# A change to a kernel

A Trainium2 kernel in raw Bass. Each change is traced through the code before it is run; then its result is given, and at the end why.

## The inputs

From the reference program:

~~~python
D_MODEL = 1024
BATCH = 1
SEQ = 512
DEPTH = 2
DEC_BATCH = 8
DEC_SEQ = 1
PAST_LEN = 4096
PAGE_SIZE = 128
N_AB = (DEPTH + 1) // 2
N_C = DEPTH // 2
EPS = 1e-6
D_A = D_MODEL // 2
CONV_W = 31
H_B = 4
D_BV = D_MODEL // 2
D_BK = D_BV // 2
DK_B = D_BK // H_B
DV_B = D_BV // H_B
GATE_RANK = 16
GATE_TAU = 16.0
GLA_CHUNK = 64
D_IN_AB = 2 * D_A + 2 * D_BK + 2 * D_BV + GATE_RANK
H_C = 16
D_NOPE = 64
D_ROPE = 32
D_V = 64
R_Q = 384
R_KV = 256
D_IN_C = R_Q + R_KV + D_ROPE
ROPE_BASE = 10000.0
MLA_SCALE = (D_NOPE + D_ROPE) ** -0.5
Q_BLOCK = 128
H_P = 8
N_KEYS = 128
N_EXPERTS = N_KEYS * N_KEYS
D_KEY = 256
D_HALF = D_KEY // 2
TOPK = 16
PEER_BLOCK = 128
kernel_name = 'hybrid_conv_gla_mla_peer_step'
~~~

The reference program's inputs, by name, type and shape:

~~~text
x_prompt: float32 [1, 512, 1024]
x_sample: float32 [8, 1, 1024]
cache_ckv: float32 [1, 320, 128, 256]
cache_kpe: float32 [1, 320, 128, 32]
state_conv: float32 [1, 8, 30, 512]
state_gla: float32 [1, 8, 4, 64, 128]
page_table: int32 [8, 32]
ab_norm: float32 [1, 1024]
ab_w_in: float32 [1, 1024, 2576]
conv_w: float32 [1, 31, 512]
conv_b: float32 [1, 512]
conv_ln_g: float32 [1, 512]
conv_ln_b: float32 [1, 512]
gla_w_gate: float32 [1, 16, 256]
gla_b_gate: float32 [1, 256]
gla_head_g: float32 [1, 128]
ab_w_out: float32 [1, 1024, 1024]
c_norm: float32 [1, 1024]
c_w_in: float32 [1, 1024, 672]
c_q_norm: float32 [1, 384]
c_kv_norm: float32 [1, 256]
c_w_q_b: float32 [1, 384, 1536]
c_w_uk: float32 [1, 256, 16, 64]
c_w_uv: float32 [1, 256, 16, 64]
c_w_out: float32 [1, 1024, 1024]
ffn_norm: float32 [2, 1024]
peer_w_q: float32 [2, 1024, 2048]
peer_keys: float32 [2, 8, 2, 128, 128]
peer_u: float32 [2, 16384, 1024]
peer_v: float32 [2, 16384, 1024]
final_norm: float32 [1024]
~~~

## The kernel

This version passes the check below. Parts that the changes do not touch are left out, as marked.

~~~python
from contextlib import ExitStack
import itertools
import numpy as np
import concourse.bass as bass
from concourse import mybir
F32 = mybir.dt.float32
I32 = mybir.dt.int32
U32 = mybir.dt.uint32
ALU = mybir.AluOpType
ACT = mybir.ActivationFunctionType
AX = mybir.AxisListType
D_MODEL, SEQ, DEC_BATCH, PAST_LEN, PAGE = 1024, 512, 8, 4096, 128
# ... lines 13 to 28 left out
NP = PAST_LEN // PAGE
# ... lines 30 to 35 left out
def signals(nc, ctx, prefix):
    made = []
    def done():
        nc.clear_and_free_semaphores(made)
        nc.all_engine_barrier()
    def sem(name):
        made.append(nc.alloc_semaphore(prefix + name))
        return made[-1]
    ctx.callback(done)
    return sem
# ... lines 46 to 48 left out
def even_layer(nc, w, out, ident, x_sb):
    with ExitStack() as ctx:
        def sb(name, shape, dt=F32):
            return ctx.enter_context(nc.sbuf_tensor("a_" + name, shape, dt))
        sem = signals(nc, ctx, "a_")
# ... lines 54 to 82 left out
        eps = sb("eps", [128, 1])
# ... lines 84 to 139 left out
        ident_in, norm_in, small_in, state_in = sem("ident_in"), sem("norm_in"), sem("small_in"), sem("state_in")
        gates_in, qk_in, glu_in, vr_in, masks_in, w_out_in = (sem(n) for n in ("gates_in", "qk_in", "glu_in", "vr_in", "masks_in", "w_out_in"))
        tail_out, gla_out = sem("tail_out"), sem("gla_out")
        eps_set, consts, attn_zero, r_gained, ubuf_ready, ubuf_mul = (sem(n) for n in ("eps_set", "consts", "attn_zero", "r_gained", "ubuf_ready", "ubuf_mul"))
        ms_act, ms_dve, root_ready, inv_ready, xs_act, xs_dve, xT_ps, xT_ready = (sem(n) for n in (
# ... lines 145 to 154 left out
        conv_ready, conv_smp, mean_ps, xc_ready, sq_ready, var_ps, lnroot_ready, ln_ready, conv_out = (sem(n) for n in (
            "conv_ready", "conv_smp", "mean_ps", "xc_ready", "sq_ready", "var_ps", "lnroot_ready", "ln_ready", "conv_out"))
        tail_ps, tail_ready, y_ps, y_used, ys_ps, ys_ready = (sem(n) for n in ("tail_ps", "tail_ready", "y_ps", "y_used", "ys_ps", "ys_ready"))
        N_SMALL = 6
        block = ctx.enter_context(nc.Block())
        @block.sync
        def _(sp):
# ... lines 162 to 190 left out
        def _(pool):
# ... lines 192 to 228 left out
        def _(act):
# ... lines 230 to 359 left out
        def _(dve):
# ... lines 361 to 444 left out
            done = {}
# ... lines 446 to 563 left out
        def _(pe):
# ... lines 565 to 724 left out
            def sample_turned():
                pe.wait_ge(smp_b, 1)
                nc.tensor.transpose(ps[3][:, 512:640], b_smp[:], ident[:]).then_inc(bT_ps, 1)
# ... lines 728 to 735 left out
            def variance(b):
                pe.wait_ge(sq_ready, b + 1)
# ... lines 738 to 754 left out
            def out_conv(t):
# ... lines 756 to 759 left out
                last.then_inc(y_ps, 1)
            def out_sample():
                pe.wait_ge(y_used, 1)
# ... lines 763 to 830 left out
RING = 8
# ... lines 832 to 834 left out
NW = NT * H_P
AHEAD = 2
PAIR = 2 * H_P
HEADS_IN = 2
NQ_HEADS = 2 * H_P
END_ORDER = (0, 1, 2, 3, NT)
PAIR_NORM = PAIR - AHEAD - 1
def peer_layer(nc, w, layer, ident, x_sb, smp, shared, out):
    last_layer = layer == 1
    SMP_AT = NW if last_layer else H_P
    SMP_ROUTE = NW - 1 if last_layer else H_P - AHEAD
    SMP_X, SMP_HEADS = NW - 4, NW - 3
    ROUND_AT = PAIR - AHEAD
    NM = NW if last_layer else NW + AHEAD
    NEXT_X = NW - 5
    BEFORE = (TOPK * NW + H_P) * layer
    SMP_ROUTE_NO = SMP_AT
    SMP_SLOT = TOPK * SMP_AT
    ENDS = (0, NT, 1, 2, 3) if layer == 0 else (0, 1, 2, 3, NT)
    END_SLOTS = tuple(itertools.accumulate(H_P if t == NT else TOPK * H_P for t in ENDS))
    with ExitStack() as ctx:
        def sb(name, shape, dt=F32):
# ... lines 857 to 863 stand in the diff
        gain = sb("gain", [128, D_MODEL])
        eps = sb("eps", [128, 1])
        iota16 = sb("iota16", [128, TOPK])
        spread = sb("spread", [DEC_BATCH, 128])
# ... lines 868 to 896 left out
        ids = sb("ids", [128, AHEAD + 1, TOPK], U32)
        gates = sb("gates", [128, AHEAD + 1, TOPK])
# ... lines 899 to 908 left out
        acc = psum("acc", [128, D_MODEL])
        q_banks = psum("q_banks", [128, 2, 512])
        turn = psum("turn", [128, 512])
# ... lines 912 to 918 stand in the diff
        rt, early, looked, routed, routed_early, rel_ready, ex_ready, ex_inverse, gates_ready, smp_step = (sem(n) for n in (
            "rt", "early", "looked", "routed", "routed_early", "rel_ready", "ex_ready", "ex_inverse", "gates_ready", "smp_step"))
        rows_in = shared.rows_in
        dotted, gelud, gated_ready, diag_ready, rows_used, acc_used = (sem(n) for n in ("dotted", "gelud", "gated_ready", "diag_ready", "rows_used", "acc_used"))
        end_set, end_in, end_sq, end_root, end_inv, y_ready, y_out = (sem(n) for n in ("end_set", "end_in", "end_sq", "end_root", "end_inv", "y_ready", "y_out"))
        R_STEPS = 18
        SMP_SUM_AT = 8 if last_layer else 5
# ... lines 926 to 948 stand in the diff
            return m + (m >= SMP_AT)
        def head_of(m):
            return H_P * (m // PAIR) + m % PAIR if m % PAIR < H_P else None
# ... lines 952 to 956 left out
        def with_sample(i):
            return layer == 0 and i < H_P
# ... lines 959 to 961 left out
        def buffer_of(t):
            return x_n[:, (t + NT * layer) % 3, :]
        def kept(m):
            return (m + NW * layer) % (AHEAD + 1)
        def hooked(n, g):
            return n >= ROUND_AT if layer == 0 else n < SMP_X
        @block.sync
        def _(sp):
            steps = itertools.chain(att["sync"](sp), smp_att["sync"](sp))
            def load_head(i):
                of = 1 if i >= NQ_HEADS else layer
                sp.dma_start(w_q[:, i % HEADS_IN], w["w_q_heads"][of, :, i % H_P]).then_inc(w_q_in[i % HEADS_IN], 16)
                sp.dma_start(keys[:, i % HEADS_IN].rearrange("p c n -> p (c n)"), w["keysT"][of][:, D_KEY * (i % H_P):D_KEY * (i % H_P) + D_KEY]).then_inc(w_q_in[i % HEADS_IN], 16)
            if layer == 0:
                sp.dma_start(gain[:], w["ffn_norm"][layer:layer + 1, :].to_broadcast([128, D_MODEL])).then_inc(gain_in, 16)
                load_head(0)
                sp.dma_start(iota16[:], w["iota16"]).then_inc(small_in, 16)
                load_head(1)
                sp.dma_start(spread[:], w["spread8"]).then_inc(small_in, 16)
                sp.dma_start(own_row[:], w["own_row"]).then_inc(small_in, 16)
                sp.dma_start(low_half[:], w["low_half"]).then_inc(small_in, 16)
# ... lines 983 to 992 stand in the diff
                        load_head(i + HEADS_IN)
                    if layer == 0 and n == PAIR and g == 0:
                        sp.wait_ge(xn_ready, NT)
                        sp.dma_start(gain[:], w["ffn_norm"][1:2, :].to_broadcast([128, D_MODEL])).then_inc(gain_in, 16)
                    if last_layer and n == SMP_X - 1 and g == 4:
                        sp.wait_ge(s_ps, score_no(NW - 1) + 1)
                        load_head(NQ_HEADS)
                        load_head(NQ_HEADS + 1)
                    if last_layer and n == SMP_X and g == 1:
                        sp.wait_ge(smp_att["done"], 1)
                        for h in range(HEADS_IN, H_P - 1):
                            w_dst, k_dst = smp_head(h)[0:2]
                            sp.dma_start(w_dst, w["w_q_heads"][layer, :, h]).then_inc(smp_w_in, 16)
                            sp.dma_start(k_dst.rearrange("p c n -> p (c n)"), w["keysT"][layer][:, D_KEY * h:D_KEY * h + D_KEY]).then_inc(smp_w_in, 16)
                    if last_layer and n == SMP_HEADS and g == 2:
                        sp.wait_ge(smp_s_ps, 1)
                        sp.dma_start(w_q[:, 0], w["w_q_heads"][layer, :, H_P - 1]).then_inc(w_q_in[0], 16)
                        sp.dma_start(keys[:, 0].rearrange("p c n -> p (c n)"), w["keysT"][layer][:, D_KEY * (H_P - 1):D_KEY * H_P]).then_inc(w_q_in[0], 16)
                    if n >= 0 and hooked(n, g):
                        next(steps, None)
            for _ in steps:
                pass
            if last_layer:
# ... lines 1016 to 1019 left out
                for e, t in enumerate(END_ORDER):
                    sp.wait_ge(y_ready, e + 1)
                    dst = out["y_prompt"][0, 128 * t:128 * t + 128, :] if t < NT else out["y_sample"][:, 0, :]
                    sp.dma_start(dst, x_sb[0:rows_of(t), t, :]).then_inc(y_out, 16)
                sp.wait_ge(y_out, 16 * len(END_ORDER))
        @block.gpsimd
        def _(pool):
            nc.gpsimd.memset(eps[:], EPS).then_inc(zeroed, 1)
            nc.gpsimd.memset(qT_smp[:], 0.0).then_inc(zeroed, 1)
            nc.gpsimd.memset(rstd[:], 1.0).then_inc(zeroed, 1)
            nc.gpsimd.memset(end_rstd[:], 1.0).then_inc(end_set, 1)
            if layer == 0:
                nc.gpsimd.memset(smp["cqT"][:], 0.0).then_inc(zeroed, 1)
                nc.gpsimd.memset(smp["self_m"][:], NEG_MASK).then_inc(zeroed, 1)
            else:
                nc.gpsimd.memset(xT[:, :, 256:288], 0.0).then_inc(zeroed, 1)
            def gather(slot, at, of=layer):
                if slot >= RING:
                    pool.wait_ge(rows_used, slot - RING + 1)
                nc.gpsimd.indirect_dma_start(out=rows[:, slot % RING, :], out_offset=None, in_=w[f"peer_uv{of}"],
                                             in_offset=bass.IndirectOffsetOnAxis(ap=at, axis=0)).then_inc(rows_in[slot % RING], 16)
# ... lines 1041 to 1061 left out
            if layer == 0:
                pool.wait_ge(routed, route_no(NW) + 1)
# ... lines 1064 to 1066 left out
        def _(act):
            steps = itertools.chain(att["scalar"](act), smp_att["scalar"](act))
            def square(t):
                n = rows_of(t)
                act.wait_ge(zeroed, 3)
                dst = buffer_of(t) if t < NT else x_smp[0:n, :]
                nc.scalar.activation(dst, x_sb[0:n, t, :], ACT.Square, scale=D_MODEL ** -0.5, accum_out=rstd[0:n, t:t + 1]).then_inc(sq_ready, 1)
            def roots(cols, squares):
                act.wait_ge(sq_ready, squares)
                nc.scalar.activation(rstd[:, cols], rstd[:, cols], ACT.Sqrt, bias=eps[:]).then_inc(root_ready, 1)
            def xT_out(t):
                for r in range(2):
                    act.wait_ge(xT_ps, 2 * t + r + 1)
                    if t >= 2:
                        act.wait_ge(q_ps, query_part(H_P * (t // 2) - 1) + 1)
                    nc.scalar.copy(xT[:, 4 * r:4 * r + 4, 128 * (t % 2):128 * (t % 2) + 128], turn[:, :].rearrange("p (k n) -> p k n", k=4)).then_inc(xT_ready, 1)
            def smp_xT_out():
                act.wait_ge(smp_xT_ps, 1)
                nc.scalar.copy(xT[:, :, 256:256 + DEC_BATCH], turn[:, 0:KC * DEC_BATCH].rearrange("p (k n) -> p k n", k=KC)).then_inc(smp_xT, 1)
            def smp_spread_out(b):
                act.wait_ge(smp_spread, b + 1)
                nc.scalar.copy(x_smp[:, 512 * b:512 * b + 512], turn[:, :]).then_inc(smp_full, 1)
            def q_out(i, part):
# ... lines 1090 to 1098 left out
                if twins:
                    u, j = divmod(i % H_P, 4)
                    if i % H_P == 0:
                        act.wait_ge(zeroed, 3)
# ... lines 1103 to 1124 left out
            def smp_q_turned(h):
                act.wait_ge(smp_qT_ps, h + 1)
                u, j = divmod(h, 4)
                if h == 0:
                    act.wait_ge(zeroed, 3)
# ... lines 1130 to 1266 left out
        def _(dve):
# ... lines 1268 to 1397 left out
            def add_to_x(done):
                t = ENDS[done]
                dve.wait_ge(rows_used, END_SLOTS[done])
                if t == NT:
# ... lines 1402 to 1404 left out
                    last.then_inc(acc_used, 1)
# ... lines 1406 to 1410 left out
                last.then_inc(acc_used, 1)
# ... lines 1412 to 1421 left out
            if layer == 0:
# ... lines 1423 to 1428 left out
                dve.wait_ge(small_in, 96)
# ... lines 1430 to 1440 left out
            for n in range(NW):
# ... lines 1442 to 1445 left out
                if n % H_P == 0 and n:
                    dve.wait_ge(xn_ready, t + 1)
                for g in range(GROUPS):
# ... lines 1449 to 1455 left out
                    if layer == 0 and n == NEXT_X and g == 2:
                        inverse(3, slice(0, 2))
                        dve.wait_ge(gain_in, 32)
                        for t in range(2):
                            nc.vector.scalar_tensor_tensor(out=buffer_of(NT + t), in0=x_sb[:, t, :], scalar=rstd[:, t:t + 1], in1=gain[:], op0=ALU.mult, op1=ALU.mult).then_inc(xn_ready, 1)
# ... lines 1461 to 1503 left out
        def _(pe):
            steps = itertools.chain(att["tensor"](pe), smp_att["tensor"](pe))
            def transpose_x(t):
                pe.wait_ge(xn_ready, t + 1)
                for r in range(2):
                    if t or r:
                        pe.wait_ge(xT_ready, 2 * t + r)
                    if t == 2 and r == 0 and layer == 0:
                        pe.wait_ge(smp_full, 2)
                    for k in range(4):
                        at = 512 * r + 128 * k
                        last = nc.tensor.transpose(turn[:, 128 * k:128 * k + 128], buffer_of(t)[:, at:at + 128], ident[:])
                    last.then_inc(xT_ps, 1)
            def smp_transpose_x():
                pe.wait_ge(smp_x, 1)
                pe.wait_ge(xT_ready, 4 * layer + 4)
                for k in range(KC):
                    last = nc.tensor.transpose(turn[:, DEC_BATCH * k:DEC_BATCH * k + DEC_BATCH], x_smp[0:DEC_BATCH, 128 * k:128 * k + 128], ident[0:DEC_BATCH, 0:DEC_BATCH])
                last.then_inc(smp_xT_ps, 1)
            def smp_spread_x(b):
                pe.wait_ge(small_in, 96)
# ... lines 1525 to 1527 left out
                nc.tensor.matmul(turn[:, :], spread[:], x_smp[0:DEC_BATCH, 512 * b:512 * b + 512], start=True, stop=True).then_inc(smp_spread, 1)
            def queries(i, part):
                p, h = divmod(i, H_P)
                no = i + 2 * (part == "late") if i < 2 else query_part(i)
# ... lines 1532 to 1538 stand in the diff
                for c in range(2):
                    for k in range(KC):
                        last = nc.tensor.matmul(q_banks[:, c, lo:hi], w_q[:, i % HEADS_IN, k, 128 * c:128 * c + 128], xT[:, k, lo:hi], start=(k == 0), stop=(k == KC - 1))
                last.then_inc(q_ps, 1)
            def scores(m):
# ... lines 1544 to 1548 left out
                for c in range(2):
                    last = nc.tensor.matmul(s_bank[:, c], qT[:, c, 128 * late:128 * late + 128], keys[:, i % HEADS_IN, c, :], start=True, stop=True)
                last.then_inc(s_ps, 1)
            def smp_queries(h):
                w_of, _, ready, count = smp_head(h)
# ... lines 1554 to 1556 left out
                else:
                    pe.wait_ge(smp_xT, 1)
                    pe.wait_ge(zeroed, 4)
                    pe.wait_ge(s_ready, score_no(NW - 1) + 1)
# ... lines 1561 to 1564 left out
            def smp_turn_queries(h):
# ... lines 1566 to 1568 left out
                else:
                    pe.wait_ge(small_in, 96)
# ... lines 1571 to 1583 left out
            def experts(slot, done, first, end):
                if first and done:
                    pe.wait_ge(acc_used, done)
# ... lines 1587 to 1617 left out
            for n in range(NW):
# ... lines 1619 to 1624 left out
                for g in range(GROUPS):
# ... lines 1626 to 1639 left out
                    if last_layer and n == SMP_X and g == 4:
                        smp_transpose_x()
                    h = 4 * (n - SMP_HEADS) + g // 2
                    if last_layer and 0 <= h < H_P and g % 2 == 0:
                        smp_queries(h)
                    if last_layer and 0 <= h < H_P and g % 2 == 1:
                        smp_turn_queries(h)
                    if last_layer and 0 < h <= H_P and g % 2 == 0:
                        smp_scores(NQ_HEADS + h - 1)
# ... lines 1649 to 1654 left out
            if SMP_AT == NW:
                sample_slots()
            for _ in steps:
                pass
PAST_PIECE, PAST_PIECES = 8, NP // 8
ROW = PAST_PIECE * (R_KV + D_ROPE)
class Shared:
# ... lines 1662 to 1668 stand in the diff
        return self.made[name]
def sample_buffers(nc, ctx):
    def sb(name, shape, dt=F32):
        return ctx.enter_context(nc.sbuf_tensor("smp_" + name, shape, dt))
    return {"row_ids": sb("row_ids", [128, DEC_BATCH * PAST_PIECES], I32),
# ... lines 1674 to 1680 stand in the diff
    ORDER = OLD + NEW
    NB = T0 + 2
    NK = 128 * NB
    PER_TILE, PER_HEAD = 8, 3
    FIRST = 1 + PER_TILE * len(ORDER)
    LEAD = 6
    HEADS_END = FIRST + LEAD + PER_HEAD * H_C
# ... lines 1688 to 1694 stand in the diff
    ck_at, k_at, tq_at, mask_at, end_at = itertools.accumulate((cq_at + 3 * 256, 2 * NK, 2 * NK, 2 * 256, NK))
    arena = sb("arena", [128, end_at])
    w_in = arena[:, 0:N_IN].rearrange("p (k n) -> p k n", k=KC)
    xs = arena[:, N_IN:N_IN + D_MODEL]
# ... lines 1699 to 1711 left out
    W_SLOTS = 4
    assert qx_at + W_SLOTS * KC * 256 <= mask_at
    assert arena_end <= Z_AT
# ... lines 1715 to 1732 left out
    w_in_in, small_in, old_in, xs_sq, root_ready, inv_ready, xs_ready, xT_ps, xT_ready, z_ps = (sem(n) for n in (
# ... lines 1734 to 1736 left out
    wqx_in, wuk_in, wuv_in, wout_in = sem("wqx_in"), sem("wuk_in"), sem("wuv_in"), [sem(f"wout_in{i}") for i in range(W_SLOTS)]
    v_ps, v_ready, k_ps, k_even, k_odd, q_ps, q_ready = (sem(n) for n in ("v_ps", "v_ready", "k_ps", "k_even", "k_odd", "q_ps", "q_ready"))
    s_ps, max_ready, e_ready, sum_inv, p_ready, pT_ps, pT_ready, pv_ps, o_used, y_ps, y_used = (sem(n) for n in (
# ... lines 1740 to 1769 left out
    def sync_steps(sp):
        sp.dma_start(w_in, w["c_w_in"][0].rearrange("(k p) n -> p k n", p=128)).then_inc(w_in_in, 16)
        sp.dma_start(kv_gain[:], w["c_kv_norm"].to_broadcast([128, R_KV])).then_inc(small_in, 16)
        for dst, name in ((sin2, "sin2"), (cos2, "cos2")):
            for j, t in enumerate(NEW):
                sp.dma_start(dst[:, j], w[name][:, t]).then_inc(small_in, 16)
        for dst, name in ((qn_col, "q_norm_cols"), (norm_col, "c_norm_cols")):
            sp.dma_start(dst[:], w[name]).then_inc(small_in, 16)
        sp.dma_start(mask, w["causal"][:, SEQ - NK:SEQ]).then_inc(small_in, 16)
        sp.dma_start(turn_q, w["turn_q"][:, :, 256 * rnd:256 * rnd + 256]).then_inc(small_in, 16)
# ... lines 1780 to 1796 left out
        def load_qx(a):
# ... lines 1798 to 1800 left out
            sp.dma_start(w_qx, w["w_qx"].rearrange("(k p) n -> p k n", p=128)[:, :, 256 * a:256 * a + 256]).then_inc(wqx_in, 16)
# ... lines 1802 to 1811 left out
        def load_out(q):
# ... lines 1813 to 1816 left out
            sp.dma_start(w_out[:, W_SLOTS - 1 - q], w["c_w_out"][0].rearrange("(k p) n -> p k n", p=128)[:, :, 256 * q:256 * q + 256]).then_inc(wout_in[q], 16)
# ... lines 1818 to 1839 left out
    def scalar_steps(act):
        def mean_square(t):
            n, j = rows_of(t), new_no(t)
            act.wait_ge(zeroed, 1)
            if rnd == 0:
                act.wait_ge(acc_used, {0: 1, NT: 2, 1: 3}[t])
            if j:
                act.wait_ge(xT_ps, 2 * j)
            nc.scalar.activation(xs[0:n, :], x_sb[0:n, t, :], ACT.Square, scale=D_MODEL ** -0.5, accum_out=rstd[0:n, j:j + 1]).then_inc(xs_sq, 1)
# ... lines 1849 to 1907 left out
    def vector_steps(dve):
# ... lines 1909 to 1913 left out
            nc.vector.tensor_scalar(smp["row_ids"][:], banks[0][:, 0:32], 128.0 / PAST_PIECE, part[:], ALU.mult, ALU.add).then_inc(ids_ready, 1)
# ... lines 1915 to 1965 left out
        def masked_max(h):
            for i in range(2):
                keys = keys_of(i)
# ... lines 1969 to 1982 left out
        def add_out(q, i):
            dve.wait_ge(y_ps, 2 * q + i + 1)
            at = slice(256 * q, 256 * q + 256)
            nc.vector.tensor_tensor(x_sb[:, T0 + i, at], x_sb[:, T0 + i, at], banks[2 * (q % 2) + i][:, 0:256], ALU.add).then_inc(y_used, 1)
# ... lines 1987 to 2013 left out
    def tensor_steps(pe):
# ... lines 2015 to 2017 left out
        def turn_rows(t):
# ... lines 2019 to 2026 left out
            for r in range(2):
# ... lines 2028 to 2030 left out
                last.then_inc(xT_ps, 1)
        def project(t, first, end):
            n, j = rows_of(t), new_no(t)
            if first == 0:
                pe.wait_ge(xT_ready, 2 * j + 2)
# ... lines 2036 to 2043 left out
        def turn_latents(t):
# ... lines 2045 to 2055 left out
            nc.tensor.transpose(banks[1][:, 256:256 + n], kz[0:n].rearrange("p r d -> p (r d)"), ident[0:n, 0:n]).then_inc(latT_ps, 1)
        def values(a):
            pe.wait_ge(wuv_in, 16 * (a + 1))
            if a:
                pe.wait_ge(q_ready, a)
            else:
                pe.wait_ge(ckvT_ready, len(ORDER))
                pe.wait_ge(cqT_ready, len(NEW))
            for b in range(NB):
                for c in range(2):
                    last = nc.tensor.matmul(banks[2][:, 128 * b:128 * b + 128], ckvT[:, c, key_cols(b)], w_uv[:, c, :], start=(c == 0), stop=(c == 1))
            last.then_inc(v_ps, 1)
        def keys(a):
# ... lines 2069 to 2073 left out
        def queries(a):
            pe.wait_ge(wqx_in, 16 * (a + 1))
# ... lines 2076 to 2103 left out
        def project_out(q, i):
            pe.wait_ge(wout_in[q], 16)
            pe.wait_ge(o_used, H_C // 2)
            if q >= 2:
                pe.wait_ge(y_used, 2 * (q - 2) + i + 1)
            for k in range(KC):
                last = nc.tensor.matmul(banks[2 * (q % 2) + i][:, 0:256], oT[:, k, 128 * i:128 * i + 128], w_out[:, W_SLOTS - 1 - q, k, :], start=(k == 0), stop=(k == KC - 1))
            last.then_inc(y_ps, 1)
        for s in range(STAGES):
# ... lines 2113 to 2129 left out
            if (a := pair_at(s, 5)) is not None:
                values(a)
            if (a := pair_at(s, 4)) is not None:
                keys(a)
            if (a := pair_at(s, 2)) is not None:
                queries(a)
            if (h := head_at(s, 2)) is not None:
                turn_weights(h)
            if (qi := out_at(s, 0)) is not None:
                project_out(*qi)
# ... lines 2140 to 2146 stand in the diff
    SETUP = 12 if rnd == 0 else 7
    NPC = PAST_PIECES * len(ROUND_SEQS)
    LAST_AT = SETUP + 4 * (NPC - 1)
    OUT_AT = LAST_AT + 12
# ... lines 2151 to 2157 stand in the diff
    past = arena[:, pg_at:pgT_at].rearrange("p (s r) -> p s r", s=PAGES)
    pagesT = arena[:, pgT_at:kpe_at].rearrange("p (c s n) -> p c s n", c=2, s=SLOTS)
    kpeT = arena[:, kpe_at:sc_at].rearrange("p (g n) -> p g n", g=2)
    sc = arena[:, sc_at:pT_at]
# ... lines 2162 to 2174 left out
    qlT, qp128, self_m, olT = smp["qlT"], smp["qp128"], smp["self_m"], smp["olT"]
# ... lines 2176 to 2181 left out
    alpha = sb("alpha", [128, 2])
    sums = sb("sums", [128, 2])
    total = sb("total", [128, 2])
    mx = sb("mx", [1, M])
    nmx = sb("nmx", [1, 4, M])
    share = sb("share", [128, 4])
    consts_in, consts, past_in = sem("consts_in"), sem("consts"), [sem(f"past_in{i}") for i in range(PAGES)]
    o_in = [sem(f"o_in{i}") for i in range(2)]
    if rnd == 0:
        wqx_in, uk_in = sem("wqx_in"), sem("uk_in")
# ... lines 2192 to 2199 stand in the diff
        "s_ps", "top_step", "e_ready", "pT_ps", "pT_ready", "o_ps", "l_step", "o_used"))
    topT_ps, mx_ready, nmx_ready, bias_ps, bias_out, share_ready, lw_ready, total_ps, inv_step, on_ready, fold_ps, olT_ready = (sem(n) for n in (
        "topT_ps", "mx_ready", "nmx_ready", "bias_ps", "bias_out", "share_ready", "lw_ready", "total_ps", "inv_step", "on_ready", "fold_ps", "olT_ready"))
    s_cols, o_cols = banks[2][:, 0:256], banks[2][:, 256:256 + R_KV]
# ... lines 2204 to 2209 left out
    def merge_stage(i, step):
        last = PAST_PIECES * i + PAST_PIECES - 1
        return SETUP + 4 * last + 7 + step * (4 if last + 1 < NPC else 1)
    def merge_at(s, step):
        for i in range(len(ROUND_SEQS)):
# ... lines 2215 to 2217 left out
    def turned_before(i, step):
        return min(PAST_PIECES * i + PAST_PIECES + 1 + step, NPC)
    def old_top(p):
        i = p // PAST_PIECES
# ... lines 2222 to 2224 left out
    def sync_steps(sp):
        def first_sum(i):
# ... lines 2227 to 2230 left out
            sp.dma_start(o_acc[:, i % 2, :], out["new_ckv_sample"][0, ROUND_SEQS[i], :, :].to_broadcast([128, R_KV])).then_inc(o_in[i % 2], 16)
        sp.dma_start(four[:], w["four"]).then_inc(consts_in, 16)
        sp.dma_start(fold[:], w["fold"]).then_inc(consts_in, 16)
        sp.dma_start(fold_h[:], w["fold_h"]).then_inc(consts_in, 16)
        for s in range(STAGES):
            if s == 0:
                sp.wait_ge(free, 8)
                if rnd == 0:
                    sp.dma_start(w_qx, w["w_qx"].rearrange("(k p) n -> p k n", p=128)).then_inc(wqx_in, 16)
                    sp.dma_start(w_ukT, w["w_ukT"]).then_inc(uk_in, 16)
            for i in range(len(ROUND_SEQS)):
                if s == SETUP + 16 * i - 4:
                    first_sum(i)
            if rnd == 1 and s == LAST_AT + 4:
                sp.wait_ge(s_ps, NPC)
                sp.dma_start(w_uv, w["c_w_uv"][0].rearrange("(k p) h n -> p k (h n)", p=128)).then_inc(uv_in, 16)
            if rnd == 1 and s == LAST_AT + 7:
                sp.wait_ge(o_ps, NPC)
                sp.dma_start(w_outs[0], w["c_w_out"][0].rearrange("(k p) n -> p k n", p=128)[:, 0:4, :]).then_inc(wout_in[0], 16)
            if rnd == 1 and s == OUT_AT:
                sp.wait_ge(oT_ps, 1)
                sp.dma_start(w_outs[1], w["c_w_out"][0].rearrange("(k p) n -> p k n", p=128)[:, 4:8, :]).then_inc(wout_in[1], 16)
            yield
    def pool_steps(pool):
        def gather_past(p):
            piece = PAST_PIECES * ROUND_SEQS[p // PAST_PIECES] + p % PAST_PIECES
            if p >= PAGES:
                pool.wait_ge(o_ps, p - PAGES + 1)
            nc.gpsimd.indirect_dma_start(out=past[:, p % PAGES, :], out_offset=None, in_=w["cache_rows"],
                                         in_offset=bass.IndirectOffsetOnAxis(ap=smp["row_ids"][:, piece:piece + 1], axis=0)).then_inc(past_in[p % PAGES], 16)
        nc.gpsimd.memset(one[:], 1.0).then_inc(consts, 1)
        for s in range(STAGES):
            if s == SETUP - (2 if rnd == 0 else 3):
                pool.wait_ge(stored, att["stores"])
                if rnd == 0:
                    pool.wait_ge(ql_ps, 1)
                else:
                    pool.wait_ge(free, 8)
                for p in range(PAGES):
                    gather_past(p)
            p = piece_at(s, -2)
            if p is not None and p >= PAGES:
                gather_past(p)
            yield
    def scalar_steps(act):
# ... lines 2276 to 2285 left out
        def latent_queries_out():
            act.wait_ge(ql_ps, 1)
            for twin in range(2):
                for odd in range(2):
                    nc.scalar.copy(qlT[:, :, :, H_C * twin:H_C * twin + H_C].rearrange("p c b (a o) -> p o c a b", o=2)[:, odd],
                                   banks[odd][:, 0:128].rearrange("p (c a b) -> p c a b", c=2, a=8)).then_inc(ql_ready, 1)
# ... lines 2292 to 2312 left out
        def shares(i):
# ... lines 2314 to 2318 left out
            nc.scalar.activation(share[:, 1:2], new_top(PAST_PIECES * i + PAST_PIECES - 1), ACT.Exp, bias=share[:, 0:1], scale=MLA_SCALE).then_inc(share_ready, 1)
        yield
        for s in range(STAGES):
# ... lines 2322 to 2340 left out
            if rnd == 1 and s == OUT_AT:
                act.wait_ge(oT_ps, 1)
                nc.scalar.copy(oT, banks[0][:, 0:KC * B].rearrange("p (k b) -> p k b", b=B)).then_inc(oT_ready, 1)
            yield
    def vector_steps(dve):
# ... lines 2346 to 2353 left out
        def rope_queries_out():
            dve.wait_ge(qp_ps, 1)
            src = banks[1][:, :].rearrange("p (h n) -> p n h", h=H_C)[:, 0:B]
            nc.vector.tensor_copy(qp128[:], src).then_inc(qp_ready, 1)
            for twin in range(2):
                nc.vector.tensor_copy(qp_self[:, :, H_C * twin:H_C * twin + H_C], src[0:32]).then_inc(qp_ready, 1)
# ... lines 2360 to 2367 left out
        def rope_query(i):
            dve.wait_ge(consts_in, 48)
            if i:
                dve.wait_ge(s_ps, PAST_PIECES * i)
            nc.vector.tensor_tensor(qpb[:], bc(qp128[:, ROUND_SEQS[i]].unsqueeze(1).unsqueeze(2), [128, 4, 2, H_C]), bc(four[:].unsqueeze(2).unsqueeze(3), [128, 4, 2, H_C]), ALU.mult).then_inc(qpb_ready, 1)
# ... lines 2373 to 2403 left out
        def weighed_sum(i):
# ... lines 2405 to 2407 left out
            dve.wait_ge(l_step, PAST_PIECES * i + PAST_PIECES)
            nc.vector.tensor_tensor(share[:, 2:3], share[:, 1:2], total[:, i % 2:i % 2 + 1], ALU.mult).then_inc(lw_ready, 1)
        def normed(i):
# ... lines 2411 to 2415 left out
            dve.wait_ge(o_used, PAST_PIECES * i + PAST_PIECES)
# ... lines 2417 to 2419 left out
        def folded(i):
            dve.wait_ge(fold_ps, i + 1)
            nc.vector.tensor_copy(olT[:, :, :, ROUND_SEQS[i]], fold_out.rearrange("p (c h) -> p c h", c=2)).then_inc(olT_ready, 1)
        def add_out():
            dve.wait_ge(y_ps, 1)
# ... lines 2425 to 2427 left out
            last.then_inc(y_used, 1)
# ... lines 2429 to 2455 left out
    def tensor_steps(pe):
        def queries():
            pe.wait_ge(wqx_in, 16)
# ... lines 2459 to 2466 left out
        def turn_queries():
# ... lines 2468 to 2474 left out
            last.then_inc(qp_ps, 1)
        def latent_queries():
            pe.wait_ge(uk_in, 16)
            pe.wait_ge(qnT_ready, 2)
            pe.wait_ge(qp_ready, 3)
# ... lines 2480 to 2484 left out
            last.then_inc(ql_ps, 1)
        def self_scores():
            pe.wait_ge(ql_ready, 4)
            for b in range(B):
                dst = banks[2][0:M, b:b + 1]
                for c in range(2):
                    nc.tensor.matmul(dst, qlT[:, c, b, :], smp["ckvT"][:, c, b:b + 1], start=(c == 0), stop=False)
                last = nc.tensor.matmul(dst, qp_self[:, b, :], smp["kpeT"][:, b:b + 1], start=False, stop=True)
            last.then_inc(self_ps, 1)
        def turn_page(bank, p, slot, done):
            for c in range(2):
                for u in range(2):
                    at = R_KV * (slot + u) + 128 * c
                    last = nc.tensor.transpose(bank[:, 256 * c + 128 * u:256 * c + 128 * u + 128], past[:, p % PAGES, at:at + 128], ident[:])
            last.then_inc(done, 1)
        def turn_pages(p, r):
            if r == 0:
                pe.wait_ge(past_in[p % PAGES], 16 * (p // PAGES + 1))
                if p == 0:
                    pe.wait_ge(free, 8)
            if p or r:
                pe.wait_ge(left_out, 3 * p + r)
            turn_page(banks[0], p, 4 * r, left_ps)
            if r == 1:
# ... lines 2509 to 2511 left out
            if r == 0 and p > PAST_PIECES:
                i, step = divmod(p - PAST_PIECES - 1, PAST_PIECES)
# ... lines 2514 to 2522 left out
        def turn_rope(p):
            pe.wait_ge(left_out, 3 * p + 2)
            for g in range(2):
                at = SLOTS * R_KV + 128 * g
                last = nc.tensor.transpose(banks[0][:, 128 * g:128 * g + 128], past[:, p % PAGES, at:at + 128], ident[:])
            last.then_inc(left_ps, 1)
        def scores(p):
# ... lines 2530 to 2532 left out
            pe.wait_ge(qpb_ready, p // PAST_PIECES + 1)
# ... lines 2534 to 2558 left out
        def turn_top(i):
            pe.wait_ge(top_step, 3 * (PAST_PIECES * i + PAST_PIECES))
            pe.wait_ge(right_act, turned_before(i, 0))
            nc.tensor.transpose(top_row, new_top(PAST_PIECES * i + PAST_PIECES - 1), ident[:]).then_inc(topT_ps, 1)
        def spread_top(i):
            pe.wait_ge(consts, 1)
# ... lines 2565 to 2567 left out
        def total_sums(i):
            pe.wait_ge(lw_ready, i + 1)
            pe.wait_ge(bias_out, i + 1)
            pe.wait_ge(consts_in, 48)
# ... lines 2572 to 2579 left out
        def values():
            pe.wait_ge(olT_ready, len(ROUND_SEQS))
            pe.wait_ge(uv_in, 16)
            for h in range(H_C):
                rows = slice(64 * (h % 2), 64 * (h % 2) + 64)
                for c in range(2):
                    last = nc.tensor.matmul(banks[0][rows, 8 * (h // 2):8 * (h // 2) + 8], w_uv[:, c, 64 * h:64 * h + 64], olT[:, c, h, :], start=(c == 0), stop=(c == 1))
            last.then_inc(oT_ps, 1)
        def project_out(a):
            if a == 0:
                pe.wait_ge(oT_ready, 1)
            pe.wait_ge(wout_in[a], 16)
# ... lines 2592 to 2594 left out
            if a == 1:
                last.then_inc(y_ps, 1)
# ... lines 2597 to 2695 left out
def program(nc, w, out):
    with ExitStack() as ctx:
        ident = ctx.enter_context(nc.sbuf_tensor("ident", [128, 128], F32))
        x_sb = ctx.enter_context(nc.sbuf_tensor("x_sb", [128, NT + 1, D_MODEL], F32))
        even_layer(nc, w, out, ident, x_sb)
        smp = sample_buffers(nc, ctx)
        shared = Shared(nc, ctx)
# ... lines 2703 to 2723 left out
~~~

## The check

Each version is built for the chip and then run in the instruction-level simulator with its race detector on. The run must end, and the outputs must be finite and agree with the reference within bounds. A version can fail by a data race, a semaphore race, a deadlock, NaN or inf, wrong values, a read of memory that it has not written, or a refusal by the build. The simulator fills memory that was never written with NaN and refuses most reads of bytes that still belong to an earlier tile.

## Change 1, to the kernel above

~~~diff
--- before.py
+++ after.py
@@ -857,7 +857,7 @@
             return shared(name, shape, dt)
         def psum(name, shape):
             return ctx.enter_context(nc.psum_tensor(f"p{layer}_{name}", shape, F32))
-        sem = signals(nc, ctx, f"p{layer}_")
+        sem = shared.signals("p_")
         rows = sb("rows", [128, RING, 2 * D_MODEL])
         w_q = sb("w_q", [128, HEADS_IN, KC, D_KEY])
         keys = sb("keys", [128, HEADS_IN, 2, N_KEYS])
@@ -912,7 +912,7 @@
         q_smp = qT[:, 0, :]
         q_cols, s_bank, smp_bank = q_banks[:, :, 0:256 + DEC_BATCH], q_banks[:, :, 512 - N_KEYS:512], turn[:, :].rearrange("p (u c n) -> p u c n", u=2, c=2)
         gain_in, small_in, zeroed = sem("gain_in"), sem("small_in"), sem("zeroed")
-        w_q_in = [sem(f"w_q_in{i}") for i in range(HEADS_IN)]
+        w_q_in = shared.w_q_in
         sq_ready, root_ready, inv_ready, xn_ready, xT_ps, xT_ready = (sem(n) for n in ("sq_ready", "root_ready", "inv_ready", "xn_ready", "xT_ps", "xT_ready"))
         smp_x, smp_xT_ps, smp_xT, smp_spread, smp_full = (sem(n) for n in ("smp_x", "smp_xT_ps", "smp_xT", "smp_spread", "smp_full"))
         q_ps, qT_ready, s_ps, s_ready, smp_s_ps, smp_half, smp_s, smp_w_in, smp_q_ps, smp_q_out, smp_qT_ps, smp_qT = (sem(n) for n in ("q_ps", "qT_ready", "s_ps", "s_ready", "smp_s_ps", "smp_half", "smp_s", "smp_w_in", "smp_q_ps", "smp_q_out", "smp_qT_ps", "smp_qT"))
@@ -926,23 +926,24 @@
         SMP_HALF_AT = (SMP_ROUTE, 0) if last_layer else (SMP_ROUTE - 1, 4)
         SPREAD_PE = ((SMP_ROUTE, 0), (SMP_ROUTE, 1)) if last_layer else ((SMP_ROUTE - 1, 5), (SMP_ROUTE - 1, 6))
         SPREAD_AT = ((SMP_ROUTE, 1), (SMP_ROUTE, 2)) if last_layer else ((SMP_ROUTE - 1, 6), (SMP_ROUTE - 1, 7))
-        att = latent_round(nc, ctx, w, out, ident, x_sb, smp, layer, turn, eps, zeroed, acc_used)
-        smp_att = sample_round(nc, ctx, w, out, ident, x_sb, smp, layer, att)
+        att = latent_round(nc, ctx, shared.signals, w, out, ident, x_sb, smp, layer, turn, eps, zeroed, acc_used)
+        smp_att = sample_round(nc, ctx, shared.signals, w, out, ident, x_sb, smp, layer, att)
         assert att["stages"] <= GROUPS * (NW - ROUND_AT if layer == 0 else PAIR_NORM)
         assert att["stages"] + smp_att["stages"] < (GROUPS * (NW - ROUND_AT) + 5 if layer == 0 else GROUPS * SMP_X)
         if last_layer:
-            for i, (done, times) in enumerate(((small_in, 96), (w_q_in[0], 32), (w_q_in[1], 32), (sq_ready, 2), (root_ready, 2), (inv_ready, 2), (xn_ready, 2), (xT_ps, 4), (xT_ready, 4),
+            shared.start_again()
+            for i, (done, times) in enumerate(((small_in, 96), (sq_ready, 2), (root_ready, 2), (inv_ready, 2), (xn_ready, 2), (xT_ps, 4), (xT_ready, 4),
                                 (q_ps, 4), (qT_ready, 4), (s_ps, 4), (s_ready, 4), (rt, 2 * R_STEPS), (looked, 8), (routed, 2), (rel_ready, 2), (ex_ready, 2), (ex_inverse, 2), (gates_ready, 2))):
                 nc.gpsimd.memset(cand2[:, i % TOPK, i // TOPK:i // TOPK + 1], 0.0).then_inc(done, times)
-            nc.all_engine_barrier()
-        block = ctx.enter_context(nc.Block())
+            nc.all_engine_barrier(sem_only=True)
+        block = ctx.enter_context(nc.Block(no_gpsimd_drain=not last_layer))
         def smp_head(h):
             if HEADS_IN <= h < H_P - 1:
                 at = (h - HEADS_IN) * (KC + 1) * D_KEY
                 return (att["arena"][:, at:at + KC * D_KEY].rearrange("p (k n) -> p k n", k=KC),
                         att["arena"][:, at + KC * D_KEY:at + KC * D_KEY + D_KEY].rearrange("p (c n) -> p c n", c=2), smp_w_in, 32 * (H_P - 1 - HEADS_IN))
             i = NQ_HEADS + (h if h < HEADS_IN else HEADS_IN)
-            return w_q[:, i % HEADS_IN], keys[:, i % HEADS_IN], w_q_in[i % HEADS_IN], 32 * (i // HEADS_IN + 1)
+            return w_q[:, i % HEADS_IN], keys[:, i % HEADS_IN], w_q_in[i % HEADS_IN], 32 * ((NQ_HEADS * layer + i) // HEADS_IN + 1)
         def first_slot(n):
             return TOPK * n + (H_P if n >= SMP_AT else 0)
         def route_no(m):
@@ -983,10 +984,10 @@
                 sp.dma_start(unit64[:], w["unit64"]).then_inc(small_in, 16)
                 sp.dma_start(own_row32[:], w["own_row32"]).then_inc(small_in, 16)
             next(steps, None)
-            for n in range(-AHEAD, NW):
+            for n in range(0 if last_layer else -AHEAD, NW):
                 i = head_of(n + AHEAD)
                 for g in range(GROUPS):
-                    if g == 4 and i is not None and i + HEADS_IN < NQ_HEADS + HEADS_IN * (layer == 0) and n + AHEAD < NW:
+                    if g == 4 and i is not None and i + HEADS_IN < NQ_HEADS + 2 * HEADS_IN * (layer == 0) and n + AHEAD < NM:
                         sp.wait_ge(s_ps, score_no(n + AHEAD + H_P) + 1)
                         if with_sample(i):
                             sp.wait_ge(smp_s_ps, i % H_P + 1)
@@ -1532,7 +1533,7 @@
                 pe.wait_ge(xT_ready, 4 * p + (2 if part == "first" else 4))
                 if part != "first" and with_sample(i):
                     pe.wait_ge(smp_xT, 1)
-                pe.wait_ge(w_q_in[i % HEADS_IN], 32 * (i // HEADS_IN + 1))
+                pe.wait_ge(w_q_in[i % HEADS_IN], 32 * ((NQ_HEADS * layer + i) // HEADS_IN + 1))
                 if no:
                     pe.wait_ge(s_ready, no if no <= 4 else 2 * i)
                 lo, hi = columns(i, part)
@@ -1662,7 +1663,19 @@
     def __init__(self, nc, ctx):
         sem = signals(nc, ctx, "p_")
         self.rows_in = [sem(f"rows_in{i}") for i in range(RING)]
-        self.nc, self.ctx, self.made = nc, ctx, {}
+        self.w_q_in = [sem(f"w_q_in{i}") for i in range(HEADS_IN)]
+        self.nc, self.ctx, self.made, self.sems = nc, ctx, {}, {}
+        self.new_sem = signals(nc, ctx, "")
+    def signals(self, prefix):
+        def sem(name):
+            if prefix + name not in self.sems:
+                self.sems[prefix + name] = self.new_sem(prefix + name)
+            return self.sems[prefix + name]
+        return sem
+    def start_again(self):
+        numbers = sorted(s.num for s in self.sems.values())
+        assert numbers == list(range(numbers[0], numbers[-1] + 1))
+        self.nc.gpsimd.sem_clear(range(numbers[0], numbers[-1] + 1))
     def __call__(self, name, shape, dt):
         if name not in self.made:
             self.made[name] = self.ctx.enter_context(self.nc.sbuf_tensor("p_" + name, shape, dt))
@@ -1674,7 +1687,7 @@
             "ckvT": sb("ckvT", [128, 2, DEC_BATCH]), "kpeT": sb("kpeT", [32, DEC_BATCH]), "cqT": sb("cqT", [128, 3, 32]),
             "qlT": sb("qlT", [128, 2, DEC_BATCH, 2 * H_C]), "qp128": sb("qp128", [128, DEC_BATCH, H_C]), "self_m": sb("self_m", [128, DEC_BATCH]),
             "olT": sb("olT", [128, 2, H_C, DEC_BATCH])}
-def latent_round(nc, ctx, w, out, ident, x_sb, smp, rnd, turn, eps, zeroed, acc_used):
+def latent_round(nc, ctx, signals, w, out, ident, x_sb, smp, rnd, turn, eps, zeroed, acc_used):
     T0 = 2 * rnd
     OLD = tuple(range(T0))
     NEW = (0, NT, 1) if rnd == 0 else (2, 3)
@@ -1688,7 +1701,7 @@
     STAGES = HEADS_END + 4 + 11
     def sb(name, shape, dt=F32):
         return ctx.enter_context(nc.sbuf_tensor(f"r{rnd}_{name}", shape, dt))
-    sem = signals(nc, ctx, f"r{rnd}_")
+    sem = signals("r_")
     N_IN = KC * D_IN_C
     Z_AT = N_IN + 2 * D_MODEL
     cq_at = Z_AT + R_Q + R_KV + 4 * D_ROPE
@@ -2140,7 +2153,7 @@
             yield
     return {"arena": arena, "banks": banks, "stored": stored, "stores": 32 * len(NEW), "stages": STAGES, "cos": cos2[:, 1], "sin": sin2[:, 1],
             "sync": sync_steps, "scalar": scalar_steps, "vector": vector_steps, "tensor": tensor_steps, "done": y_used}
-def sample_round(nc, ctx, w, out, ident, x_sb, smp, rnd, att):
+def sample_round(nc, ctx, signals, w, out, ident, x_sb, smp, rnd, att):
     B, SLOTS, PAGES = DEC_BATCH, PAST_PIECE, 3
     M = 2 * H_C
     ROUND_SEQS = ((0, 1), (2, 3, 4, 5, 6, 7))[rnd]
@@ -2151,7 +2164,7 @@
     STAGES = LAST_AT + 12 if rnd == 0 else OUT_AT + 7
     def sb(name, shape, dt=F32):
         return ctx.enter_context(nc.sbuf_tensor(f"s{rnd}_{name}", shape, dt))
-    sem = signals(nc, ctx, f"s{rnd}_")
+    sem = signals("s_")
     arena, banks, free, stored = att["arena"], att["banks"], att["done"], att["stored"]
     pg_at, pgT_at, kpe_at, sc_at, pT_at, acc_at, on_at, arena_end = itertools.accumulate((0, PAGES * ROW, 2 * SLOTS * 128, 256, 256, 256, 2 * R_KV, R_KV))
     assert arena_end <= arena.shape[1]
@@ -2192,8 +2205,8 @@
         qs_ps, qn_out, qp_step, qnT_ps, qnT_ready, qp_ps, qp_ready, ql_ps, ql_ready, self_ps, self_ready = (sem(n) for n in (
             "qs_ps", "qn_out", "qp_step", "qnT_ps", "qnT_ready", "qp_ps", "qp_ready", "ql_ps", "ql_ready", "self_ps", "self_ready"))
     else:
-        uv_in, wout_in = sem("uv_in"), [sem(f"wout_in{a}") for a in range(2)]
-        oT_ps, oT_ready, y_ps, y_used = sem("oT_ps"), sem("oT_ready"), sem("y_ps"), sem("y_used")
+        uv_in, wout_in = sem("uk_in"), [sem("wqx_in"), sem("wout_in1")]
+        oT_ps, oT_ready, y_ps, y_used = (sem(n) for n in ("ql_ps", "ql_ready", "qp_ps", "qp_ready"))
     left_ps, left_out, right_ps, right_act, right_dve, qpb_ready = (sem(n) for n in (
         "left_ps", "left_out", "right_ps", "right_act", "right_dve", "qpb_ready"))
     s_ps, top_step, e_ready, pT_ps, pT_ready, o_ps, l_step, o_used = (sem(n) for n in (
~~~

### Trace

1. Hunks in order.
- `peer_layer` `sem`: names now come from `shared.signals("p_")`, common to both layers, not freed after layer 0.
- `w_q_in`: one pair for the whole program.
- Rounds take `shared.signals`. Layer 1 calls `start_again()`, loses the two `w_q_in` memsets, and uses `all_engine_barrier(sem_only=True)`. Layer 0's block gets `no_gpsimd_drain=True`.
- `smp_head`: the `w_q_in` target gains `NQ_HEADS * layer`.
- SP loop: layer 1 starts at n = 0; layer 0 may load up to head 19 and use m up to `NM`.
- `queries`: same new target.
- `Shared`: `w_q_in`, `sems`, `signals`, `start_again`.
- `latent_round` and `sample_round`: prefixes `r_` and `s_`; round 1 of the sample takes over round 0's names.

2. Head loads, layer 0. NW = 32, AHEAD = 2, PAIR = 16, so m = n+2 runs 0 to 33. `head_of(0)` = 0 loads head 2; `head_of(22)` = 14 loads 16; `head_of(23)` = 15 loads 17. New: `head_of(32)` = 16 and `head_of(33)` = 17, with 18 and 19 below 16 + 4 = 20 and m below `NM` = 34, load 18 and 19. `of = 1 if i >= NQ_HEADS` and `i % H_P` = 2, 3 give layer 1's heads 2 and 3. These are the heads that layer 1 used to load at n = -2 and -1, and its loop now starts at 0.

3. Counts on `w_q_in[0]`. Layer 0 loads heads 0, 2, ..., 18: ten loads, 320. In layer 0, i = 16 waits 32*(16//2+1) = 288, and in layer 1 i = 2 waits 320. At n = 0, `head_of(2)` = 2 loads 4, so i = 4 waits 352, the eleventh load. The last head load is 14, the sixteenth load, 512; i = 14 waits 32*(15+1) = 512. `load_head(NQ_HEADS)` is the seventeenth, and `smp_head(0)` waits 32*(32//2+1) = 544. The final load of head 7 is the eighteenth; i = 18 waits 32*18 = 576. Slot 1 goes the same way to 544. Dropping the two 32-step memsets therefore agrees: the carried 288 replaces them.

4. Does the load of 18 overwrite slot 0 while head 16 is read? It waits for `s_ps, score_no(m + H_P) + 1`, with m + 8 = 40. `score_no` and the PE loop's call lines are left out. Layer 1's memsets add 4 to `s_ps`, `s_ready`, `q_ps` and `qT_ready`, which stand for two heads with both parts already scored in layer 0. Scores of head 16 therefore occur there, and a late score follows the queries that read `w_q[:, 0]`. `queries(17)` waits `s_ready` 2*17 = 34, so both scores of head 16 precede it. PE matmuls complete in program order by the Trainium skill's page on TensorE, so `s_ps` covers both the weight and key reads.

5. Could that wait stop SP and lock the PE? At n = 20, m = 22, SP holds the same kind of wait with `hooked` steps running behind it. At n = 30 the remaining SP steps are late ones of the round. The exact place of `scores(40)` is left out; nothing printed shows it needing an SP step behind the wait.

6. May the loads of 18 and 19 still be in flight at the clear? Yes: no wait in layer 0 covers 320. `w_q_in` is made by `signals(nc, ctx, "p_")` and never enters `self.sems`, so the clear skips it. `w_q` and `keys` come from `shared(...)` and keep their bytes. Layer 1's wait for 320 closes the read. `rows_in` is likewise outside `self.sems`, so prefetched gathers may also straddle the clear.

7. Which cleared semaphores can still receive an increment? SP's `gain_in` is waited at 32 and `small_in` at 96 (six loads). The past gathers' `past_in` is waited by the PE in `turn_pages` for each piece, and `consts` in `spread_top`. `stored` is waited by Pool. Pool's `zeroed` and `end_set` memsets stand at the head of its queue, ahead of the `consts` memset that the PE waits for, on a strict FIFO engine. The other engines meet at the end of layer 0's block; only Pool's drain is dropped. The body of Block's exit is not printed. The clear runs on Pool itself.

8. Are the numbers one range? `start_again` asserts it, after both rounds have made their names. Layer 0's names are drawn in a run before its block; layer 1 adds only names such as `wout_in1`. Whether a block's own semaphores could break the run rests on the allocator, which is not shown. The two lists outside `sems` are allocated before it begins.

9. Reused names in sample round 1: `uk_in`, `wqx_in`, `ql_ps`, `ql_ready`, `qp_ps`, `qp_ready`. Round 0's branch is the `if`, this is the `else`. Pool's `pool.wait_ge(ql_ps, 1)` is under `rnd == 0`, and round 1 takes `free`. The waits of `latent_queries` and `self_scores` on these names belong to round 0's setup. After the clear each starts from 0, and `uv_in` 16, `wout_in[a]` 16, `oT_ps` 1 hold. The prefixes keep `r_wqx_in` apart from `s_wqx_in`.

10. `all_engine_barrier(sem_only=True)`: do the eighteen memsets and their increments finish before layer 1 starts? The Trainium skill's PSUM page warns that an increment on a sequencer-only instruction may fire while an engine instruction is in flight; whether this form adds a drain is not printed. Suppose none. The PE's first `queries(2)` waits `xT_ready` 4 and `s_ready` 4; the `s_ready` memset is eleventh, so in Pool's FIFO the `q_ps` and `s_ps` increments are already in. For `rt`, twelfth, a wait of 36 + k needs all 36 of Pool's plus the k of layer 1, so no wait is met early. The clear precedes the memsets on the same queue and the barrier follows it.

11. The bytes: the memsets after `rt` write single `cand2` columns, which routing uses later. Without a drain the barrier alone would not order them with DVE's first `cand2` write. The route lines are left out. In time, many cycles of queries, scores and sorts come between, but a detector looks at edges rather than at time. This is the weakest place.

12. Does removing layer 0's closing barrier free memory early? The r0 and s0 arenas are left after the block. Their Pool writers are the past gathers, each waited through `past_in`, and `one`, waited through `consts`. In-flight gathers write `rows`, which is shared. The `ids` they index are kept in three slots: route 2 of layer 1 writes slot (2+32) % 3 = 1, while the prefetch for route 0 reads slot 2.

13. Weighing: every count printed agrees, and the in-flight DMAs land on semaphores that the clear leaves alone. The riskiest new access is the clear plus memsets under a drainless barrier; it is closed for counts by `s_ready` 4 and by the full-total waits, and for `cand2` the barrier alone does not close it. A race there, or a range broken in the assert, is possible but is not shown by the printed lines. The forecast is a pass, with a race at this boundary next.

Verdict before the run: it passes the check (chance of passing: 64 in 100).

### Result

The version deadlocked.

~~~text
DeadlockException: Deadlock detected!
simulate(): machine quiescent with 54 timeline(s) still parked — deadlock:
  core 0 I-16173: parked on SemWait { wait: SyncWait { sync_type: semaphore, id: 174, ant_name: Some("r_latT_ps"), wait_mode: sem_ge_imm, wait_value: Some(1), wait_reg: None }, receive_overhead_ns: 0 }
  core 0 I-16360: parked on Pool's wait for descriptor-ring space: semaphore 211 is at 0 and must reach 32, the software DGE's count for a DMA issued earlier. If it was cleared without a dma_reset, or decremented other than by inc_swdge_sem(mode="sub"), Pool hangs here on hardware too.
  core 0 I-18597: parked on SemWait { wait: SyncWait { sync_type: semaphore, id: 146, ant_name: Some("p_dotted"), wait_mode: sem_ge_imm, wait_value: Some(10), wait_reg: None }, receive_overhead_ns: 8 }
  core 0 I-23222: parked on SemWait { wait: SyncWait { sync_type: semaphore, id: 101, ant_name: Some("p_rows_in1"), wait_mode: sem_ge_imm, wait_value: Some(1072), wait_reg: None }, receive_overhead_ns: 7 }
[cut]
~~~

## Trying a fix

The printed message parks Pool on descriptor-ring space: semaphore 211 is at 0 and must reach 32 for a software-DGE DMA issued earlier. The message is cut; no name is given for 211. `rows_in` lies outside `sems`, so of the printed Pool gathers only those on `past_in` use a cleared semaphore; 211 is likely one of these three. Round 0 issues 8 pieces over three pages, leaving 48, 48 and 32. `start_again` zeroes them with `sem_clear`, but the ring still expects the old totals. Pool stops, so `p_rows_in1` misses 1072 = 16 * 67, slot 9 of layer 1 after 65 gathers; `p_dotted` 10 and likely `r_latT_ps` stall behind it. A repair can keep the gathers' counts. Carrying them needs no further semaphore or reset.

~~~diff
--- before.py
+++ after.py
@@ -928,5 +928,5 @@
         SPREAD_AT = ((SMP_ROUTE, 1), (SMP_ROUTE, 2)) if last_layer else ((SMP_ROUTE - 1, 6), (SMP_ROUTE - 1, 7))
         att = latent_round(nc, ctx, shared.signals, w, out, ident, x_sb, smp, layer, turn, eps, zeroed, acc_used)
-        smp_att = sample_round(nc, ctx, shared.signals, w, out, ident, x_sb, smp, layer, att)
+        smp_att = sample_round(nc, ctx, shared.signals, shared.past_in, w, out, ident, x_sb, smp, layer, att)
         assert att["stages"] <= GROUPS * (NW - ROUND_AT if layer == 0 else PAIR_NORM)
         assert att["stages"] + smp_att["stages"] < (GROUPS * (NW - ROUND_AT) + 5 if layer == 0 else GROUPS * SMP_X)
@@ -1665,4 +1665,5 @@
         self.rows_in = [sem(f"rows_in{i}") for i in range(RING)]
         self.w_q_in = [sem(f"w_q_in{i}") for i in range(HEADS_IN)]
+        self.past_in = [sem(f"past_in{i}") for i in range(3)]
         self.nc, self.ctx, self.made, self.sems = nc, ctx, {}, {}
         self.new_sem = signals(nc, ctx, "")
@@ -2154,5 +2155,5 @@
     return {"arena": arena, "banks": banks, "stored": stored, "stores": 32 * len(NEW), "stages": STAGES, "cos": cos2[:, 1], "sin": sin2[:, 1],
             "sync": sync_steps, "scalar": scalar_steps, "vector": vector_steps, "tensor": tensor_steps, "done": y_used}
-def sample_round(nc, ctx, signals, w, out, ident, x_sb, smp, rnd, att):
+def sample_round(nc, ctx, signals, past_in, w, out, ident, x_sb, smp, rnd, att):
     B, SLOTS, PAGES = DEC_BATCH, PAST_PIECE, 3
     M = 2 * H_C
@@ -2199,5 +2200,5 @@
     nmx = sb("nmx", [1, 4, M])
     share = sb("share", [128, 4])
-    consts_in, consts, past_in = sem("consts_in"), sem("consts"), [sem(f"past_in{i}") for i in range(PAGES)]
+    consts_in, consts = sem("consts_in"), sem("consts")
     o_in = [sem(f"o_in{i}") for i in range(2)]
     if rnd == 0:
@@ -2513,5 +2514,6 @@
         def turn_pages(p, r):
             if r == 0:
-                pe.wait_ge(past_in[p % PAGES], 16 * (p // PAGES + 1))
+                before = (2 * PAST_PIECES * rnd + PAGES - 1 - p % PAGES) // PAGES
+                pe.wait_ge(past_in[p % PAGES], 16 * (before + p // PAGES + 1))
                 if p == 0:
                     pe.wait_ge(free, 8)
~~~

The three semaphores leave the cleared range, so the ring finds its totals. `before` is 0 in round 0 and 3, 3, 2 in round 1; the first waits there are 64, 64 and 48, one gather beyond the carried counts. Three names move between lists, so the semaphore total stays and the range stays unbroken. A left-out wait on `past_in`, or a race at the layer boundary under the barrier without a drain, could still show. A pass is somewhat likelier. Chance of passing: 66 in 100.

The patched version passed the check.

The pass confirms that keeping `past_in` out of the clear and carrying its counts cures the fault; the patched version was not run on a chip. The moved allocation and the `before` term were tested only together. No order is added; of the change, only the clearing of these three semaphores is given up. That `r_latT_ps` stalled behind Pool stays a guess at left-out lines. The printed code shows no other cleared Pool-DMA semaphore.

## Why change 1 failed

The deciding rule comes from the message: Pool's wait for descriptor-ring space reads the completion count of a software-DGE DMA issued earlier, even when the kernel's own waits on that count are all met. A clear without a `dma_reset` breaks it while Pool has still to make that wait. Before the change, each round's `signals` ended in `clear_and_free_semaphores(made)`, which likely kept this accounting right; its body is not printed. The message says Pool "hangs here on hardware too"; no chip run is shown.

The trace in hindsight. Step 7 went wrong. It asked "Which cleared semaphores can still receive an increment?" and closed `past_in` because it "is waited by the PE in `turn_pages` for each piece". That shows only that the data landed. It assumed that a consumed count has no further reader, and never asked whether Pool itself reads it again for ring space.

The printed code gave a clue: `rows_in`, the other printed Pool-DMA semaphore list, stays outside `self.sems`, while `past_in` does not. Step 6 noticed the first half and explained it only by gathers in flight. Step 9 followed the reused sample names without returning to `past_in`. Step 13 then repeated the error: it called the clear "closed for counts" by the kernel's own waits, with Pool's ring-space wait left out.

The counts in step 3 hold. The possible `cand2` race of step 11 and the assert of step 8 stand in lines that the patched version leaves unchanged, and neither was reported there.

To carry over. When a change clears semaphores in mid-program, check separately those incremented by Pool-issued DMAs: a count already met by its consumer may still be read by Pool for descriptor-ring space, so a bare `sem_clear` can hang it.
